# A change to a kernel

A Trainium2 kernel in raw Bass. Each change is traced through the code before it is run; then its result is given, and at the end why.

## The inputs

From the reference program:

~~~python
D_MODEL = 1024
BATCH = 1
SEQ = 4096
DEPTH = 1
CHUNK = 64
N_MIXERS = 4
HEAD_DIM = 64
W_MIX = D_MODEL
N_HEADS = W_MIX // HEAD_DIM
N_KV_HEADS = 4
KV_W = N_KV_HEADS * HEAD_DIM
SWA_WINDOW = 128
SWA_PREV_CHUNKS = SWA_WINDOW // CHUNK - 1
CHUNK_PREV = 8
REL_CLIP = 128
CONV_WIDTH = 3
N_MEM = 256
MEM_HEADS = 4
MEM_HEAD_DIM = 128
MEM_W = MEM_HEADS * MEM_HEAD_DIM
BRANCH_W = W_MIX + MEM_W
DECAY_LORA = 64
ICLR_LORA = 64
RWKV_HEADS = N_HEADS
RWKV_HEAD_DIM = HEAD_DIM
GN_EPS = 64e-5
NORM_EPS = 1e-6
NEG_INF = -1e30
P_A = 3 * W_MIX
P_B = W_MIX + 2 * KV_W
P_C = 3 * W_MIX
P_D = 3 * W_MIX + DECAY_LORA + ICLR_LORA
P_MIX = (P_A, P_B, P_C, P_D)
kernel_name = 'interleaved_chunk_causal_hybrid_trunk'
_drawn_inputs = setup_inputs
def setup_inputs(seed: int = 0) -> dict:
    key = jax.random.key(seed)
    ks = jax.random.split(key, 26)
    f32 = jnp.float32
    def nrm(k, shape, scale):
        return jax.random.normal(k, shape, f32) * scale
    n_a, n_b, n_c, n_d = _n_of(0), _n_of(1), _n_of(2), _n_of(3)
    extra = BRANCH_W + MEM_W
    return {
        'x': nrm(ks[0], (BATCH, SEQ, D_MODEL), 1.0),
        'mem': nrm(ks[1], (BATCH, N_MEM, D_MODEL), 1.0),
        'pre_norm': 1.0 + nrm(ks[2], (DEPTH, D_MODEL), 0.1),
        'post_norm': 1.0 + nrm(ks[3], (DEPTH, D_MODEL), 0.1),
        'mem_norm': 1.0 + nrm(ks[4], (DEPTH, D_MODEL), 0.1),
        'w_mem_kv': nrm(ks[5], (DEPTH, D_MODEL, 2 * MEM_W), D_MODEL ** -0.5),
        'w_out': nrm(ks[6], (DEPTH, BRANCH_W, D_MODEL), BRANCH_W ** -0.5),
        'w_in_a': nrm(ks[7], (n_a, D_MODEL, P_A + extra), D_MODEL ** -0.5),
        'conv_a': nrm(ks[8], (n_a, CONV_WIDTH, W_MIX), CONV_WIDTH ** -0.5),
        'w_in_b': nrm(ks[9], (n_b, D_MODEL, P_B + extra), D_MODEL ** -0.5),
        'sinks_b': nrm(ks[10], (n_b, N_HEADS), 1.0),
        'w_in_c': nrm(ks[11], (n_c, D_MODEL, P_C + extra), D_MODEL ** -0.5),
        'relbias_c': nrm(ks[12], (n_c, N_HEADS, 2 * REL_CLIP + 1), 0.5),
        'w_in_d': nrm(ks[13], (n_d, D_MODEL, P_D + extra), D_MODEL ** -0.5),
        'mu_d': jax.random.uniform(ks[14], (n_d, P_D), f32, 0.0, 1.0),
        'w0_d': jax.random.uniform(ks[15], (n_d, W_MIX), f32, -2.0, 4.0),
        'w2_d': nrm(ks[16], (n_d, DECAY_LORA, W_MIX), DECAY_LORA ** -0.5),
        'a0_d': nrm(ks[17], (n_d, W_MIX), 0.5),
        'a2_d': nrm(ks[18], (n_d, ICLR_LORA, W_MIX), ICLR_LORA ** -0.5),
        'kk_d': 0.85 + nrm(ks[19], (n_d, W_MIX), 0.1),
        'ka_d': 1.0 + nrm(ks[20], (n_d, W_MIX), 0.1),
        'rk_d': nrm(ks[21], (n_d, W_MIX), 0.1),
        'lnw_d': 1.0 + nrm(ks[22], (n_d, W_MIX), 0.1),
        'lnb_d': nrm(ks[23], (n_d, W_MIX), 0.02),
    }
def setup_inputs(seed=0):
    import zlib
    import numpy as np
    out = dict(_drawn_inputs(seed))
    spreads = {}
    factors = {'mem_norm': 7.083}
    for name, (base, spread) in spreads.items():
        noise = np.random.default_rng([zlib.crc32(name.encode()), seed]).standard_normal(out[name].shape)
        drawn = base * np.exp(spread * noise) if base else spread * noise
        out[name] = __import__('jax').numpy.asarray(drawn.astype(out[name].dtype))
    for name, factor in factors.items():
        out[name] = (out[name] * factor).astype(out[name].dtype)
    return out
~~~

## The kernel

This version passes the check below. Parts that the changes do not touch are left out, as marked.

~~~python
from contextlib import ExitStack
import concourse.bass as bass
from concourse import mybir
P = 128
D = 1024
SEQ = 4096
TILE = 512
NT = SEQ // TILE
SUB = TILE // P
KT = D // P
CH = D // P
CONV = 3
HALO = CONV - 1
MH = 4
HD = 128
NM = 256
MT = NM // P
# ... lines 18 to 23 stand in the diff
PAIR_BLOCKS = 2 * HEAD_BLOCKS
IN_BLOCKS = MH * HEAD_BLOCKS
OUT_BLOCKS = BT * D // BLOCK
TILE_BLOCKS = IN_BLOCKS + OUT_BLOCKS
AHEAD = 3
RAW = 2
RING = AHEAD + 1
# ... lines 31 to 39 stand in the diff
    ALU = mybir.AluOpType
    ACT = mybir.ActivationFunctionType
    AX = mybir.AxisListType
    ds = bass.ds
    with ExitStack() as ctx:
        def sb(name, shape, dt=f32):
            return ctx.enter_context(nc.sbuf_tensor(name, [P] + list(shape), dt))
        def sem(name):
            return ctx.enter_context(nc.semaphore(name))
        w_raw = sb("w_raw", [RAW, BLOCK])
        w_hi = sb("w_hi", [RING, BLOCK], f32r)
        w_lo = sb("w_lo", [RING, BLOCK], f32r)
        h_hi = sb("h_hi", [KT, TILE], f32r)
        h_lo = sb("h_lo", [KT, TILE], f32r)
        g_hi = sb("g_hi", [BT, TILE], f32r)
        g_lo = sb("g_lo", [BT, TILE], f32r)
        k_hi = sb("k_hi", [MH, NM], f32r)
        k_lo = sb("k_lo", [MH, NM], f32r)
        v_hi = sb("v_hi", [MT, MH * HD], f32r)
        v_lo = sb("v_lo", [MT, MH * HD], f32r)
        vh_hi = sb("vh_hi", [MT, HD], f32r)
        vh_lo = sb("vh_lo", [MT, HD], f32r)
        q_hi = sb("q_hi", [TILE], f32r)
# ... lines 63 to 87 stand in the diff
        yrs = sb("yrs", [SUB])
        rmax = sb("rmax", [SUB])
        nmax = sb("nmax", [SUB])
        rsum = sb("rsum", [SUB])
        rinv = sb("rinv", [SUB])
        psum = ctx.enter_context(nc.psum_tensor("banks", [P, 8, HALF], f32))
# ... lines 94 to 118 stand in the diff
        q_hi_done = sem("q_hi_done")
        q_lo_done = sem("q_lo_done")
# ... lines 121 to 126 left out
        turned_done = sem("turned_done")
        pt_hi_done = sem("pt_hi_done")
        pt_lo_done = sem("pt_lo_done")
        pv_done = sem("pv_done")
        c_done = sem("c_done")
        halo_in = sem("halo_in")
        z_done = sem("z_done")
# ... lines 134 to 137 left out
        b_used = sem("b_used")
        silu_done = sem("silu_done")
        gated = sem("gated")
        g_hi_done = sem("g_hi_done")
        g_lo_done = sem("g_lo_done")
        y_left_done = sem("y_left_done")
        y_right_done = sem("y_right_done")
        ysq_done = sem("ysq_done")
# ... lines 146 to 148 left out
        y_scaled = sem("y_scaled")
        y_final = sem("y_final")
        block = ctx.enter_context(nc.Block())
        def per_tile(i):
            return len(range(i, SUB, RES))
        def flat(ap):
            return ap.rearrange("p a b -> p (a b)")
        @block.sync
# ... lines 157 to 162 stand in the diff
                load(m, m % RAW, blocks[m])
            with sp.Fori(0, NT) as t:
                with sp.Fori(0, TILE_BLOCKS // RAW) as pair:
                    for i in range(RAW):
                        m = NKV + t * TILE_BLOCKS + pair * RAW + i
                        sp.wait_ge(w_lo_done, m - RAW + 1)
                        src = blocks[ds(NKV + pair * RAW + i, 1), :, :].rearrange("a p n -> p (a n)")
# ... lines 170 to 187 stand in the diff
                pool.dma_start(x_res[:, s % RES, :], x[ds((t * SUB + s) * P, P), :]).then_inc(x_res_dma[s % RES], 16)
            def tile(t, more):
# ... lines 190 to 199 stand in the diff
                    pool.dma_start(out[ds((t * SUB + s) * P, P), :], x_res[:, s % RES, :]).then_inc(out_dma[s % RES], 16)
                    if s + RES < SUB:
                        pool.wait_ge(out_dma[s], (t * 2 + 1) * 16)
                        pool.sem_inc(pool_passed, 1)
# ... lines 204 to 210 stand in the diff
        @block.scalar
        def _(act):
            def hi_of(m_half, m, slot):
# ... lines 214 to 257 stand in the diff
            def head_step(t, hp, i):
                h = t * MH + hp * 2 + i
                j = h * 2
                n = NKV + t * TILE_BLOCKS + hp * PAIR_BLOCKS + i * HEAD_BLOCKS
                half = NKV // 2 + t * (TILE_BLOCKS // 2) + hp * (PAIR_BLOCKS // 2) + i * (HEAD_BLOCKS // 2)
                def ahead(p):
                    a = i * HEAD_BLOCKS + p + AHEAD
# ... lines 265 to 271 stand in the diff
                def hi_of_gated(item, dst):
                    act.wait_ge(gated, CREDIT + h * 3 + item + 1)
                    nc.scalar.activation(dst, mix[:], ACT.Copy).then_inc(g_hi_done, 1)
                ahead(Q)
                came(Q)
                nc.scalar.activation(q_hi[:], psum[:, 0, :], ACT.Copy).then_inc(q_hi_done, 1)
                ahead(C0)
                came(C0)
                act.wait_ge(z_done, CREDIT + j)
# ... lines 281 to 286 stand in the diff
                for s in range(SUB):
# ... lines 288 to 334 stand in the diff
                        act.wait_ge(y_right_done, t * (SUB - 1) + s + 1)
# ... lines 336 to 342 stand in the diff
            with act.Fori(0, NT - 1) as t:
                with act.Fori(0, MH // 2) as hp:
# ... lines 345 to 347 left out
            with act.Fori(0, MH // 2) as hp:
                for i in range(2):
                    head_step(NT - 1, hp, i)
            out_step(NT - 1, False)
        @block.vector
        def _(dve):
            def lo_of(m, slot):
# ... lines 355 to 397 stand in the diff
                def ahead(p):
                    a = i * HEAD_BLOCKS + p + AHEAD
                    lo_of(n + p + AHEAD, a % RING)
                def came(p):
                    dve.wait_ge(blocks_done, n + p + 1)
                def make_z(p, jj):
                    j = h * 2 + jj
                    own = hp * 4 + i * 2 + jj
                    halo = flat(z_halo[:, ds(own, 1), :])
                    dve.wait_ge(b_used, CREDIT + j)
                    nc.vector.tensor_scalar(z[:, 0:HALO], halo, 1.0, None, ALU.mult).then_inc(halo_in, 1)
                    came(p)
                    dve.wait_ge(c_done, j + 1)
                    nc.vector.tensor_tensor(z[:, HALO:], psum[:, 2, :], c_sb[:], ALU.mult).then_inc(z_done, 1)
                    dve.wait_ge(halo_in, j + 1)
                    dve.wait_ge(z_done, CREDIT + j + 1)
                    nc.vector.tensor_scalar(halo, z[:, TILE:TILE + HALO], 1.0, None, ALU.mult).then_inc(halo_out, 1)
                def convolve(p, jj):
# ... lines 416 to 418 left out
                    dve.wait_ge(g_lo_done, CREDIT + h * 3 + jj)
                    nc.vector.tensor_scalar(mix[:], z[:, 2:2 + TILE], w[:, 2:3], None, ALU.mult).then_inc(tap2_done, 1)
                    dve.wait_ge(tap2_done, j + 1)
                    nc.vector.scalar_tensor_tensor(out=mix[:], in0=z[:, 1:1 + TILE], scalar=w[:, 1:2], in1=mix[:],
                                                   op0=ALU.mult, op1=ALU.add).then_inc(tap1_done, 1)
                    dve.wait_ge(tap1_done, j + 1)
                    nc.vector.scalar_tensor_tensor(out=mix[:], in0=z[:, 0:TILE], scalar=w[:, 0:1], in1=mix[:],
                                                   op0=ALU.mult, op1=ALU.add).then_inc(tap0_done, 1)
                    came(p)
                    dve.wait_ge(tap0_done, j + 1)
                    nc.vector.tensor_tensor(mix[:], psum[:, 3, :], mix[:], ALU.mult).then_inc(b_used, 1)
                def gate_it(item, silu_n, src, at):
                    dve.wait_ge(silu_done, silu_n)
                    nc.vector.tensor_tensor(mix[:], src, silu[:], ALU.mult).then_inc(gated, 1)
                    dve.wait_ge(g_hi_done, h * 3 + item + 1)
                    nc.vector.tensor_tensor(flat(g_lo[:, ds(at, 1), :]), mix[:],
                                            flat(g_hi[:, ds(at, 1), :]).bitcast(f32), ALU.subtract).then_inc(g_lo_done, 1)
                ahead(Q)
                dve.wait_ge(q_hi_done, h + 1)
                nc.vector.tensor_tensor(q_lo[:], psum[:, 0, :], q_hi[:].bitcast(f32), ALU.subtract).then_inc(q_lo_done, 1)
                ahead(C0)
                for src, dst in ((v_hi, vh_hi), (v_lo, vh_lo)):
                    nc.vector.tensor_scalar(dst[:], src[:, :, ds((hp * 2 + i) * HD, HD)].bitcast(f32), 1.0, None,
# ... lines 442 to 452 stand in the diff
                dve.wait_ge(rinv_done, h + 1)
# ... lines 454 to 469 stand in the diff
                gate_it(1, CREDIT + h * 3 + 2, mix[:], hp * 4 + i * 2 + 1)
                ahead(MG)
                dve.wait_ge(pv_done, h + 1)
                dve.wait_ge(g_lo_done, CREDIT + h * 3 + 2)
# ... lines 474 to 515 stand in the diff
                        head_step(t, hp, i)
                out_step(t, True)
            with dve.Fori(0, MH // 2) as hp:
                for i in range(2):
                    head_step(NT - 1, hp, i)
            out_step(NT - 1, False)
        @block.tensor
        def _(pe):
            def product(dst, left, right, first, last):
                (a, b), (c, d) = left, right
# ... lines 526 to 549 stand in the diff
                    pe.wait_ge(kv_lo_done, MT)
                for kk in range(2):
                    k = (m - MH) * 2 + kk
                    for a in range(MT):
                        rows = [u[:, k, a * P:(a + 1) * P] for u in (g_hi, g_lo)]
                        w = [u[:, m % RING, kk * HALF:(kk + 1) * HALF] for u in (w_hi, w_lo)]
# ... lines 556 to 562 stand in the diff
                n = NKV + t * TILE_BLOCKS + hp * PAIR_BLOCKS + i * HEAD_BLOCKS
                def project(p, bank):
                    slot = (i * HEAD_BLOCKS + p) % RING
                    pe.wait_ge(w_lo_done, n + p + 1)
                    for k in range(KT):
# ... lines 568 to 578 stand in the diff
                head = hp * 2 + i
                keys = [flat(a[:, ds(head, 1), :]) for a in (k_hi, k_lo)]
# ... lines 581 to 615 stand in the diff
                    if not right:
                        step = t * MH + (b if b < MH else MH - 1)
                        pe.wait_ge(g_lo_done, CREDIT + step * 3 + (2 if b < MH else 3))
                    for kk in range(2):
                        k = 2 * b + kk
# ... lines 621 to 643 stand in the diff
                        head_step(t, hp, i)
                out_step(t, True)
            with pe.Fori(0, MH // 2) as hp:
                for i in range(2):
                    head_step(NT - 1, hp, i)
            out_step(NT - 1, False)
def kernel(**inputs):
# ... lines 651 to 662 left out
    order += [wide_block(w_kv, k, MH * HD) for k in range(0, KT, 2)]
    for h in range(MH):
        order.append(proj_block(w_in, q_col + h * P))
        for j in (2 * h, 2 * h + 1):
            order += [proj_block(w_in, col + j * P) for col in (c_col, u_col, b_col, gate_col)]
# ... lines 668 to 681 stand in the diff
    nc = bacc.Bacc("TRN2", target_bir_lowering=False, num_devices=1)
    arrays, args = {}, []
    for name, a in ins.items():
        arrays[f"in_{name}"] = np.ascontiguousarray(a)
# ... lines 686 to 690 left out
~~~

## The check

Each version is built for the chip and then run in the instruction-level simulator with its race detector on. The run must end, and the outputs must be finite and agree with the reference within bounds. A version can fail by a data race, a semaphore race, a deadlock, NaN or inf, wrong values, a read of memory that it has not written, or a refusal by the build. The simulator fills memory that was never written with NaN and refuses most reads of bytes that still belong to an earlier tile.

## Change 1, to the kernel above

~~~diff
--- before.py
+++ after.py
@@ -18,6 +18,8 @@
 BR = D + MH * HD
 BT = BR // P
 HALF = 512
+PAIRS = KT // 2
+MPAIRS = 2
 BLOCK = 1024
 NKV = 2 * MH * HD * D // (P * BLOCK)
 HEAD_BLOCKS = 2 + 2 * 4
@@ -31,9 +33,9 @@
 RES = 3
 EPS = 1e-6
 SCALE = HD ** -0.5
-CREDIT = 1
+CREDIT = 2
 Q, C0, U0, B0, G0, C1, U1, B1, G1, MG = range(HEAD_BLOCKS)
-def trunk(nc, x, mem, pre_g, post_g, mem_g, conv, blocks, out):
+def trunk(nc, x, x_t, mem, in_gains, post_g, conv, blocks, out):
     f32 = mybir.dt.float32
     f32r = mybir.dt.float32r
     bf16 = mybir.dt.bfloat16
@@ -63,25 +65,26 @@
         q_lo = sb("q_lo", [TILE], f32r)
         pt_hi = sb("pt_hi", [MT, TILE], f32r)
         pt_lo = sb("pt_lo", [MT, TILE], f32r)
-        x_in = sb("x_in", [SUB, D])
+        x_in = sb("x_in", [KT, TILE])
         x_res = sb("x_res", [RES, D])
-        pre_gain = sb("pre_gain", [D])
+        mem_in = x_res[:, 0:2, :].rearrange("p a (k m) -> p (a k) m", m=NM)
+        gains = sb("gains", [2, KT])
         post_gain = sb("post_gain", [D])
         y_left = sb("y_left", [SUB, HALF])
         probs = y_left[:, 0:2, :].rearrange("p a (b m) -> p (a b) m", b=2)
-        mem_gain = y_left[:, 2:4, :].rearrange("p a b -> p (a b)")
+        squares = y_left[:].rearrange("p a b -> p (a b)")
+        sq_sum = sb("sq_sum", [2 * TILE])
+        rs_all = sb("rs_all", [TILE])
+        ones = sb("ones", [P])
         conv_w = sb("conv_w", [CH, CONV])
         z_halo = sb("z_halo", [CH, HALO])
         z = sb("z", [HALO + TILE])
         c_sb = sb("c_sb", [TILE])
         mix = sb("mix", [TILE])
         silu = sb("silu", [TILE])
-        junk = sb("junk", [D], bf16)
+        junk = sb("junk", [HALF], bf16)
         ident = sb("ident", [P])
         eps = sb("eps", [1])
-        sq = sb("sq", [SUB])
-        sd = sb("sd", [SUB])
-        rs = sb("rs", [SUB])
         ysq = sb("ysq", [2, SUB])
         yss = sb("yss", [SUB])
         ysd = sb("ysd", [SUB])
@@ -94,25 +97,27 @@
         scores = psum[:, 4:6, :].rearrange("p a (b m) -> p (a b) m", b=2)
         probs_t = psum[:, 6:8, :]
         mem_o = psum[:, 4, :]
-        def turned(s):
-            return psum[:, 4 + 2 * (s % 2):6 + 2 * (s % 2), :].rearrange("p a (b n) -> p (a b) n", b=4)
+        token_sums = psum[:, 5, :]
         w_in_dma = [sem(f"w_in_dma{i}") for i in range(RAW)]
-        x_in_dma = [sem(f"x_in_dma{i}") for i in range(SUB)]
+        x_in_dma = sem("x_in_dma")
         x_res_dma = [sem(f"x_res_dma{i}") for i in range(RES)]
         out_dma = [sem(f"out_dma{i}") for i in range(RES)]
-        gain_dma = sem("gain_dma")
+        mem_dma = sem("mem_dma")
+        gains_dma = sem("gains_dma")
+        post_dma = sem("post_dma")
         consts_set = sem("consts_set")
         pool_passed = sem("pool_passed")
         w_hi_done = sem("w_hi_done")
         w_lo_done = sem("w_lo_done")
         blocks_done = sem("blocks_done")
         sq_done = sem("sq_done")
+        sq_added = sem("sq_added")
+        sums_done = sem("sums_done")
         sd_done = sem("sd_done")
         rs_done = sem("rs_done")
-        rows_normed = sem("rows_normed")
-        rows_turned = sem("rows_turned")
-        rows_hi = sem("rows_hi")
-        rows_lo = sem("rows_lo")
+        normed = sem("normed")
+        h_hi_done = sem("h_hi_done")
+        h_lo_done = sem("h_lo_done")
         kv_hi_done = sem("kv_hi_done")
         kv_lo_done = sem("kv_lo_done")
         vh_done = sem("vh_done")
@@ -157,6 +162,7 @@
         def _(sp):
             def load(m, slot, src):
                 sp.dma_start(w_raw[:, slot, :], src).then_inc(w_in_dma[slot], 16)
+            sp.dma_start(mem_in, mem).then_inc(mem_dma, 16)
             for m in range(NKV):
                 if m >= RAW:
                     sp.wait_ge(w_lo_done, m - RAW + 1)
@@ -170,18 +176,15 @@
                         load(m, i, src)
         @block.gpsimd
         def _(pool):
-            pool.dma_start(x_res[:, 0, :], mem[0:P, :]).then_inc(x_res_dma[0], 16)
-            pool.dma_start(x_res[:, 1, :], mem[P:2 * P, :]).then_inc(x_res_dma[1], 16)
-            pool.dma_start(mem_gain, mem_g).then_inc(gain_dma, 16)
-            for s in range(SUB):
-                pool.dma_start(x_in[:, s, :], x[s * P:(s + 1) * P, :]).then_inc(x_in_dma[s], 16)
-            pool.dma_start(pre_gain[:], pre_g).then_inc(gain_dma, 16)
-            pool.dma_start(post_gain[:], post_g).then_inc(gain_dma, 16)
-            pool.dma_start(conv_w[:], conv).then_inc(gain_dma, 16)
-            pool.memset(ident[:], 0.0).then_inc(consts_set, 1)
+            pool.dma_start(gains[:], in_gains).then_inc(gains_dma, 16)
+            pool.dma_start(x_in[:], x_t[0]).then_inc(x_in_dma, 16)
+            pool.dma_start(conv_w[:], conv).then_inc(post_dma, 16)
+            pool.dma_start(post_gain[:], post_g).then_inc(post_dma, 16)
+            pool.memset(ones[:], 1.0).then_inc(consts_set, 1)
             pool.memset(eps[:], EPS).then_inc(consts_set, 1)
             pool.memset(z_halo[:], 0.0).then_inc(consts_set, 1)
-            pool.wait_ge(consts_set, 3)
+            pool.memset(ident[:], 0.0).then_inc(consts_set, 1)
+            pool.wait_ge(consts_set, 4)
             pool.affine_select(out=ident[:], in_=ident[:], compare_op=ALU.not_equal, fill=1.0, base=0,
                                pattern=[[-1, P]], channel_multiplier=1).then_inc(consts_set, 1)
             def load_residual(t, s):
@@ -190,10 +193,9 @@
                 for s in range(RES):
                     load_residual(t, s)
                 if more:
-                    for s in range(SUB):
-                        pool.wait_ge(rows_turned, MT + t * SUB + s + 1)
-                        pool.sem_inc(pool_passed, 1)
-                        pool.dma_start(x_in[:, s, :], x[ds(((t + 1) * SUB + s) * P, P), :]).then_inc(x_in_dma[s], 16)
+                    pool.wait_ge(h_lo_done, MPAIRS + (t + 1) * PAIRS)
+                    pool.sem_inc(pool_passed, 1)
+                    pool.dma_start(x_in[:], x_t[ds(t + 1, 1)].rearrange("a p k n -> p (a k) n")).then_inc(x_in_dma, 16)
                 for s in range(SUB):
                     pool.wait_ge(y_final, CREDIT + t * SUB + s + 1)
                     pool.sem_inc(pool_passed, 1)
@@ -204,7 +206,7 @@
                         load_residual(t, s + RES)
                 for i in range(RES):
                     pool.wait_ge(out_dma[i], (t + 1) * per_tile(i) * 16)
-            pool.wait_ge(rows_turned, MT)
+            pool.wait_ge(h_lo_done, MPAIRS)
             with pool.Fori(0, NT - 1) as t:
                 tile(t, True)
             tile(NT - 1, False)
@@ -214,44 +216,43 @@
                 act.wait_ge(w_in_dma[slot % RAW], (m_half + 1) * 16)
                 act.wait_ge(blocks_done, m - RING + 1)
                 nc.scalar.activation(w_hi[:, slot, :], w_raw[:, slot % RAW, :], ACT.Copy).then_inc(w_hi_done, 1)
-            def rows_hi_of(r, s, dst):
-                act.wait_ge(rows_turned, r + 1)
-                nc.scalar.activation(dst, turned(s), ACT.Copy).then_inc(rows_hi, 1)
+            def square(which, src):
+                act.wait_ge(sq_added, which)
+                nc.scalar.activation(squares, flat(src), ACT.Square).then_inc(sq_done, 1)
+            def root(nth, dst, src):
+                act.wait_ge(sums_done, nth)
+                nc.scalar.activation(dst, src, ACT.Sqrt, scale=1.0 / D, bias=eps[:]).then_inc(sd_done, 1)
+            def hi_of_pair(tile, a):
+                act.wait_ge(normed, (tile + 1) * KT + 2 * a + 2)
+                nc.scalar.activation(h_hi[:, 2 * a:2 * a + 2, :], x_in[:, 2 * a:2 * a + 2, :], ACT.Copy).then_inc(h_hi_done, 1)
+            def first_hi(m):
+                act.wait_ge(w_in_dma[m % RAW], (m // RAW + 1) * 16)
+                if m >= RING:
+                    act.wait_ge(blocks_done, m - RING + 1)
+                nc.scalar.activation(w_hi[:, m % RING, :], w_raw[:, m % RAW, :], ACT.Copy).then_inc(w_hi_done, 1)
             act.sem_inc(silu_done, CREDIT)
-            act.wait_ge(consts_set, 4)
-            sq_n = 0
-            for s in range(MT):
-                act.wait_ge(x_res_dma[s], 16)
-                if sq_n:
-                    act.wait_ge(sq_done, sq_n)
-                nc.scalar.activation(junk[:], x_res[:, s, :], ACT.Square, accum_out=sq[:, s:s + 1]).then_inc(sq_done, 1)
-                sq_n += 1
-            act.wait_ge(sq_done, sq_n)
-            nc.scalar.activation(sd[:, 0:MT], sq[:, 0:MT], ACT.Sqrt, scale=1.0 / D, bias=eps[:]).then_inc(sd_done, 1)
+            act.wait_ge(mem_dma, 16)
+            nc.scalar.activation(squares, flat(mem_in), ACT.Square).then_inc(sq_done, 1)
+            act.wait_ge(consts_set, 5)
+            root(1, rs_all[:, 0:NM], token_sums[:, 0:NM])
             for m in range(AHEAD):
-                act.wait_ge(w_in_dma[m % RAW], (m // RAW + 1) * 16)
-                nc.scalar.activation(w_hi[:, m, :], w_raw[:, m % RAW, :], ACT.Copy).then_inc(w_hi_done, 1)
-            for s in range(MT):
-                rows_hi_of(s, s, g_hi[:, 0:KT, s * P:(s + 1) * P])
-            act.wait_ge(rs_done, 1)
-            for s in range(SUB):
-                act.wait_ge(x_in_dma[s], 16)
-                act.wait_ge(sq_done, sq_n)
-                nc.scalar.activation(junk[:], x_in[:, s, :], ACT.Square, accum_out=sq[:, s:s + 1]).then_inc(sq_done, 1)
-                sq_n += 1
-            act.wait_ge(sq_done, sq_n)
-            nc.scalar.activation(sd[:], sq[:], ACT.Sqrt, scale=1.0 / D, bias=eps[:]).then_inc(sd_done, 1)
-            for s in range(SUB):
-                rows_hi_of(MT + s, s, h_hi[:, :, s * P:(s + 1) * P])
+                first_hi(m)
+            for a in range(MPAIRS):
+                ks = slice(a * KT // 2, (a + 1) * KT // 2)
+                act.wait_ge(normed, (a + 1) * KT // 2)
+                nc.scalar.activation(g_hi[:, ks, 0:NM], mem_in[:, ks, :], ACT.Copy).then_inc(h_hi_done, 1)
+            act.wait_ge(x_in_dma, 16)
+            square(3, x_in[:, 0:KT // 2, :])
+            square(4, x_in[:, KT // 2:, :])
             for m in range(NKV):
-                n = m + AHEAD
-                act.wait_ge(w_in_dma[n % RAW], (n // RAW + 1) * 16)
-                if n >= RING:
-                    act.wait_ge(blocks_done, n - RING + 1)
-                nc.scalar.activation(w_hi[:, n % RING, :], w_raw[:, n % RAW, :], ACT.Copy).then_inc(w_hi_done, 1)
+                first_hi(m + AHEAD)
                 if 1 <= m <= MH:
                     act.wait_ge(blocks_done, m)
                     nc.scalar.activation(k_hi[:, m - 1, :], psum[:, m - 1, 0:NM], ACT.Copy).then_inc(kv_hi_done, 1)
+                if m == MH - 1:
+                    root(2, rs_all[:], token_sums)
+                if m >= MH:
+                    hi_of_pair(0, m - MH)
             act.wait_ge(blocks_done, NKV)
             for m in range(MT):
                 nc.scalar.activation(v_hi[:, m, :], psum[:, m, :], ACT.Copy).then_inc(kv_hi_done, 1)
@@ -265,7 +266,7 @@
                     hi_of(half + (p + AHEAD) // 2, n + p + AHEAD, a % RING)
                 def came(p):
                     act.wait_ge(blocks_done, n + p + 1)
-                def gate(p, bank, jj, item):
+                def gate(p, bank, item):
                     came(p)
                     act.wait_ge(gated, CREDIT + h * 3 + item)
                     nc.scalar.activation(silu[:], psum[:, bank, :], ACT.Silu).then_inc(silu_done, 1)
@@ -281,6 +282,7 @@
                 nc.scalar.activation(c_sb[:], psum[:, 1, :], ACT.Copy).then_inc(c_done, 1)
                 ahead(U0)
                 ahead(B0)
+                ahead(G0)
                 act.wait_ge(nmax_done, h + 1)
                 if i == 0:
                     act.wait_ge(y_final, CREDIT + t * SUB)
@@ -288,47 +290,45 @@
                     op = nc.scalar.activation(probs[:, s, :], scores[:, s, :], ACT.Exp, scale=SCALE,
                                               bias=nmax[:, s:s + 1], accum_out=rsum[:, s:s + 1])
                     op.then_inc(exp_done, 1)
-                ahead(G0)
-                gate(G0, 0, 0, 0)
+                gate(G0, 0, 0)
                 ahead(C1)
-                act.wait_ge(turned_done, h + 1)
-                nc.scalar.activation(flat(pt_hi[:]), flat(probs_t), ACT.Copy).then_inc(pt_hi_done, 1)
                 hi_of_gated(0, flat(g_hi[:, ds(hp * 4 + i * 2, 1), :]))
                 came(C1)
                 act.wait_ge(z_done, CREDIT + j + 1)
                 nc.scalar.activation(c_sb[:], psum[:, 1, :], ACT.Copy).then_inc(c_done, 1)
                 ahead(U1)
                 ahead(B1)
+                act.wait_ge(turned_done, h + 1)
+                nc.scalar.activation(flat(pt_hi[:]), flat(probs_t), ACT.Copy).then_inc(pt_hi_done, 1)
                 ahead(G1)
-                gate(G1, 0, 1, 1)
+                gate(G1, 0, 1)
                 ahead(MG)
                 hi_of_gated(1, flat(g_hi[:, ds(hp * 4 + i * 2 + 1, 1), :]))
-                gate(MG, 1, 2, 2)
+                gate(MG, 3, 2)
                 hi_of_gated(2, flat(g_hi[:, ds(hp * 2 + i + CH, 1), :]))
             def out_step(t, more):
                 n = NKV + t * TILE_BLOCKS + IN_BLOCKS
                 half = NKV // 2 + t * (TILE_BLOCKS // 2) + IN_BLOCKS // 2
-                r = MT + (t + 1) * SUB
-                if more:
-                    for s in range(SUB):
-                        act.wait_ge(x_in_dma[s], (t + 2) * 16)
-                        act.wait_ge(sq_done, r + s)
-                        nc.scalar.activation(junk[:], x_in[:, s, :], ACT.Square, accum_out=sq[:, s:s + 1]).then_inc(sq_done, 1)
-                    act.wait_ge(sq_done, r + SUB)
-                    nc.scalar.activation(sd[:], sq[:], ACT.Sqrt, scale=1.0 / D, bias=eps[:]).then_inc(sd_done, 1)
+                nth = t + 1
                 for p in range(OUT_BLOCKS):
                     if more or p + AHEAD < OUT_BLOCKS:
                         hi_of(half + (p + AHEAD) // 2, n + p + AHEAD, (p + AHEAD) % RING)
-                    if more and 2 <= p < 2 + SUB:
-                        s = p - 2
-                        rows_hi_of(r + s, s, h_hi[:, :, s * P:(s + 1) * P])
+                    if more and p == 0:
+                        act.wait_ge(x_in_dma, (nth + 1) * 16)
+                        act.wait_ge(turned_done, (t + 1) * MH)
+                        square(3 + nth * 4, x_in[:, 0:KT // 2, :])
+                    if more and p == 1:
+                        square(4 + nth * 4, x_in[:, KT // 2:, :])
+                    if more and p == 4:
+                        root(nth + 2, rs_all[:], token_sums)
+                    if more and 5 <= p < 5 + PAIRS:
+                        hi_of_pair(nth, p - 5)
                     if p == OUT_BLOCKS // 2:
                         act.wait_ge(blocks_done, n + p)
                         for s in range(SUB):
-                            nc.scalar.activation(y_left[:, s, :], psum[:, s, :], ACT.Copy).then_inc(y_left_done, 1)
-                        for s in range(SUB):
-                            act.wait_ge(ysq_done, t * 2 * SUB + s) if s else None
-                            nc.scalar.activation(junk[:, 0:HALF], psum[:, s, :], ACT.Square,
+                            if s:
+                                act.wait_ge(ysq_done, t * 2 * SUB + s)
+                            nc.scalar.activation(junk[:], psum[:, s, :], ACT.Square,
                                                  accum_out=ysq[:, 0, s:s + 1]).then_inc(ysq_done, 1)
                 for s in range(SUB):
                     if s < SUB - 1:
@@ -336,7 +336,7 @@
                     else:
                         act.wait_ge(blocks_done, n + OUT_BLOCKS)
                     act.wait_ge(ysq_done, t * 2 * SUB + SUB + s)
-                    nc.scalar.activation(junk[:, 0:HALF], psum[:, 4 + s, :], ACT.Square,
+                    nc.scalar.activation(junk[:], psum[:, 4 + s, :], ACT.Square,
                                          accum_out=ysq[:, 1, s:s + 1]).then_inc(ysq_done, 1)
                 act.wait_ge(yss_done, t + 1)
                 nc.scalar.activation(ysd[:], yss[:], ACT.Sqrt, scale=1.0 / D, bias=eps[:]).then_inc(ysd_done, 1)
@@ -355,43 +355,69 @@
                 dve.wait_ge(w_hi_done, m + 1)
                 nc.vector.tensor_tensor(w_lo[:, slot, :], w_raw[:, slot % RAW, :], w_hi[:, slot, :].bitcast(f32),
                                         ALU.subtract).then_inc(w_lo_done, 1)
-            def rows_lo_of(r, s, hi, lo):
-                dve.wait_ge(rows_hi, r + 1)
-                nc.vector.tensor_tensor(lo, turned(s), hi.bitcast(f32), ALU.subtract).then_inc(rows_lo, 1)
-            def norm_rows(s, rows, gain):
-                nc.vector.scalar_tensor_tensor(out=rows, in0=rows, scalar=rs[:, s:s + 1], in1=gain,
-                                               op0=ALU.mult, op1=ALU.mult).then_inc(rows_normed, 1)
+            def inverse(nth, n):
+                dve.wait_ge(sd_done, nth)
+                nc.vector.reciprocal(rs_all[:, 0:n], rs_all[:, 0:n]).then_inc(rs_done, 1)
+                dve.wait_ge(rs_done, nth)
+            def norm(rows, k, which, n):
+                nc.vector.scalar_tensor_tensor(out=rows[:, k, :], in0=rows[:, k, :], scalar=gains[:, which, k:k + 1],
+                                               in1=rs_all[:, 0:n], op0=ALU.mult, op1=ALU.mult).then_inc(normed, 1)
+            def lo_of_pair(tile, a):
+                dve.wait_ge(h_hi_done, MPAIRS + tile * PAIRS + a + 1)
+                ks = slice(2 * a, 2 * a + 2)
+                nc.vector.tensor_tensor(h_lo[:, ks, :], x_in[:, ks, :], h_hi[:, ks, :].bitcast(f32),
+                                        ALU.subtract).then_inc(h_lo_done, 1)
+            def add_squares(tile, half):
+                before = 3 + tile * 4
+                dve.wait_ge(sq_done, 1 + tile * 2 + half + 1)
+                if not half:
+                    dve.wait_ge(sq_added, before)
+                    nc.vector.tensor_tensor(sq_sum[:], squares[:, 0:2 * TILE], squares[:, 2 * TILE:], ALU.add).then_inc(sq_added, 1)
+                    return
+                for i in range(2):
+                    dve.wait_ge(sq_added, before + 1 + i)
+                    nc.vector.tensor_tensor(sq_sum[:], squares[:, i * 2 * TILE:(i + 1) * 2 * TILE], sq_sum[:],
+                                            ALU.add).then_inc(sq_added, 1)
+                dve.wait_ge(sq_added, before + 3)
+                nc.vector.tensor_tensor(sq_sum[:, 0:TILE], sq_sum[:, 0:TILE], sq_sum[:, TILE:], ALU.add).then_inc(sq_added, 1)
             for credited in (z_done, b_used, gated, g_lo_done, y_final):
                 dve.sem_inc(credited, CREDIT)
-            dve.wait_ge(sd_done, 1)
-            nc.vector.reciprocal(rs[:, 0:MT], sd[:, 0:MT]).then_inc(rs_done, 1)
-            dve.wait_ge(gain_dma, 64)
-            dve.wait_ge(rs_done, 1)
-            for s in range(MT):
-                norm_rows(s, x_res[:, s, :], mem_gain)
+            dve.wait_ge(sq_done, 1)
+            nc.vector.tensor_tensor(sq_sum[:], squares[:, 0:4 * NM], squares[:, 4 * NM:], ALU.add).then_inc(sq_added, 1)
+            for i, n in ((1, 2 * NM), (2, NM)):
+                dve.wait_ge(sq_added, i)
+                nc.vector.tensor_tensor(sq_sum[:, 0:n], sq_sum[:, 0:n], sq_sum[:, n:2 * n], ALU.add).then_inc(sq_added, 1)
+            dve.wait_ge(gains_dma, 16)
+            inverse(1, NM)
+            for k in range(KT):
+                norm(mem_in, k, 1, NM)
             for m in range(AHEAD):
                 lo_of(m, m)
-            for s in range(MT):
-                rows_lo_of(s, s, g_hi[:, 0:KT, s * P:(s + 1) * P], g_lo[:, 0:KT, s * P:(s + 1) * P])
-            dve.wait_ge(sd_done, 2)
-            dve.wait_ge(rows_normed, MT)
-            nc.vector.reciprocal(rs[:], sd[:]).then_inc(rs_done, 1)
-            dve.wait_ge(rs_done, 2)
-            for s in range(SUB):
-                norm_rows(s, x_in[:, s, :], pre_gain[:])
-            for s in range(SUB):
-                rows_lo_of(MT + s, s, h_hi[:, :, s * P:(s + 1) * P], h_lo[:, :, s * P:(s + 1) * P])
+            for a in range(MPAIRS):
+                ks = slice(a * KT // 2, (a + 1) * KT // 2)
+                dve.wait_ge(h_hi_done, a + 1)
+                nc.vector.tensor_tensor(g_lo[:, ks, 0:NM], mem_in[:, ks, :], g_hi[:, ks, 0:NM].bitcast(f32),
+                                        ALU.subtract).then_inc(h_lo_done, 1)
+            add_squares(0, 0)
+            add_squares(0, 1)
             for m in range(NKV):
                 lo_of(m + AHEAD, (m + AHEAD) % RING)
                 if 1 <= m <= MH:
                     dve.wait_ge(kv_hi_done, m)
                     nc.vector.tensor_tensor(k_lo[:, m - 1, :], psum[:, m - 1, 0:NM], k_hi[:, m - 1, :].bitcast(f32),
                                             ALU.subtract).then_inc(kv_lo_done, 1)
+                if m == MH - 1:
+                    inverse(2, TILE)
+                if m >= MH:
+                    for k in (2 * (m - MH), 2 * (m - MH) + 1):
+                        norm(x_in, k, 0, TILE)
+                    lo_of_pair(0, m - MH)
             for m in range(MT):
                 dve.wait_ge(kv_hi_done, MH + m + 1)
                 nc.vector.tensor_tensor(v_lo[:, m, :], psum[:, m, :], v_hi[:, m, :].bitcast(f32),
                                         ALU.subtract).then_inc(kv_lo_done, 1)
             dve.wait_ge(kv_lo_done, MH + MT)
+            dve.wait_ge(post_dma, 32)
             def head_step(t, hp, i):
                 h = t * MH + hp * 2 + i
                 n = NKV + t * TILE_BLOCKS + hp * PAIR_BLOCKS + i * HEAD_BLOCKS
@@ -442,11 +468,12 @@
                                             ALU.mult).then_inc(vh_done, 1)
                 ahead(U0)
                 make_z(U0, 0)
+                ahead(B0)
                 dve.wait_ge(scores_done, h + 1)
                 nc.vector.tensor_reduce(rmax[:], scores, AX.X, ALU.max).then_inc(rmax_done, 1)
                 dve.wait_ge(rmax_done, h + 1)
                 nc.vector.tensor_scalar(nmax[:], rmax[:], -SCALE, None, ALU.mult).then_inc(nmax_done, 1)
-                ahead(B0)
+                ahead(G0)
                 convolve(B0, 0)
                 dve.wait_ge(exp_done, (h + 1) * SUB)
                 nc.vector.reciprocal(rinv[:], rsum[:]).then_inc(rinv_done, 1)
@@ -454,16 +481,15 @@
                 for s in range(SUB):
                     nc.vector.tensor_scalar(probs[:, s, :], probs[:, s, :], rinv[:, s:s + 1], None,
                                             ALU.mult).then_inc(probs_done, 1)
-                ahead(G0)
+                ahead(C1)
                 dve.wait_ge(b_used, CREDIT + h * 2 + 1)
                 gate_it(0, CREDIT + h * 3 + 1, mix[:], hp * 4 + i * 2)
-                ahead(C1)
+                ahead(U1)
+                make_z(U1, 1)
+                ahead(B1)
                 dve.wait_ge(pt_hi_done, h + 1)
                 nc.vector.tensor_tensor(flat(pt_lo[:]), flat(probs_t), flat(pt_hi[:]).bitcast(f32),
                                         ALU.subtract).then_inc(pt_lo_done, 1)
-                ahead(U1)
-                make_z(U1, 1)
-                ahead(B1)
                 convolve(B1, 1)
                 ahead(G1)
                 dve.wait_ge(b_used, CREDIT + h * 2 + 2)
@@ -474,42 +500,40 @@
                 gate_it(2, CREDIT + h * 3 + 3, mem_o, hp * 2 + i + CH)
             def out_step(t, more):
                 n = NKV + t * TILE_BLOCKS + IN_BLOCKS
-                r = MT + (t + 1) * SUB
+                nth = t + 1
                 for p in range(OUT_BLOCKS):
                     if more or p + AHEAD < OUT_BLOCKS:
                         lo_of(n + p + AHEAD, (p + AHEAD) % RING)
-                    if more and p == 0:
-                        dve.wait_ge(sd_done, t + 3)
-                        nc.vector.reciprocal(rs[:], sd[:]).then_inc(rs_done, 1)
-                        dve.wait_ge(rs_done, t + 3)
                     if more and p < 2:
-                        for s in (2 * p, 2 * p + 1):
-                            norm_rows(s, x_in[:, s, :], pre_gain[:])
-                    if more and 2 <= p < 2 + SUB:
-                        s = p - 2
-                        rows_lo_of(r + s, s, h_hi[:, :, s * P:(s + 1) * P], h_lo[:, :, s * P:(s + 1) * P])
+                        add_squares(nth, p)
+                    if more and p == 4:
+                        inverse(nth + 2, TILE)
+                    if more and 5 <= p < 5 + PAIRS:
+                        for k in (2 * (p - 5), 2 * (p - 5) + 1):
+                            norm(x_in, k, 0, TILE)
+                        lo_of_pair(nth, p - 5)
+                    if p == OUT_BLOCKS // 2:
+                        for s in range(SUB):
+                            dve.wait_ge(ysq_done, t * 2 * SUB + s + 1)
+                            nc.vector.tensor_tensor(y_left[:, s, :], psum[:, s, :], post_gain[:, 0:HALF],
+                                                    ALU.mult).then_inc(y_left_done, 1)
                 dve.wait_ge(ysq_done, (t + 1) * 2 * SUB)
                 nc.vector.tensor_tensor(yss[:], ysq[:, 0, :], ysq[:, 1, :], ALU.add).then_inc(yss_done, 1)
                 dve.wait_ge(ysd_done, t + 1)
                 nc.vector.reciprocal(yrs[:], ysd[:]).then_inc(yrs_done, 1)
                 dve.wait_ge(yrs_done, t + 1)
-                def scale_y(s):
-                    for half, src in ((0, y_left[:, s, :]), (1, psum[:, 4 + s, :])):
-                        nc.vector.scalar_tensor_tensor(
-                            out=src, in0=src, scalar=yrs[:, s:s + 1], in1=post_gain[:, half * HALF:(half + 1) * HALF],
-                            op0=ALU.mult, op1=ALU.mult).then_inc(y_scaled, 1)
-                def add_x(s):
+                for s in range(SUB):
                     i = s % RES
-                    before = 1 if i < MT else 0
-                    dve.wait_ge(x_res_dma[i], (before + t * per_tile(i) + s // RES + 1) * 16)
-                    for half, src in ((0, y_left[:, s, :]), (1, psum[:, 4 + s, :])):
-                        dve.wait_ge(y_scaled, (t * SUB + s) * 2 + half + 1)
-                        cols = x_res[:, i, half * HALF:(half + 1) * HALF]
-                        op = nc.vector.tensor_tensor(cols, src, cols, ALU.add)
-                    op.then_inc(y_final, 1)
-                for s in range(SUB):
-                    scale_y(s)
-                    add_x(s)
+                    left, right = x_res[:, i, 0:HALF], x_res[:, i, HALF:]
+                    y_right = psum[:, 4 + s, :]
+                    nc.vector.scalar_tensor_tensor(out=y_right, in0=y_right, scalar=yrs[:, s:s + 1],
+                                                   in1=post_gain[:, HALF:], op0=ALU.mult, op1=ALU.mult).then_inc(y_scaled, 1)
+                    dve.wait_ge(x_res_dma[i], (t * per_tile(i) + s // RES + 1) * 16)
+                    dve.wait_ge(y_left_done, t * SUB + s + 1)
+                    nc.vector.scalar_tensor_tensor(out=left, in0=y_left[:, s, :], scalar=yrs[:, s:s + 1], in1=left,
+                                                   op0=ALU.mult, op1=ALU.add)
+                    dve.wait_ge(y_scaled, t * SUB + s + 1)
+                    nc.vector.tensor_tensor(right, y_right, right, ALU.add).then_inc(y_final, 1)
             with dve.Fori(0, NT - 1) as t:
                 with dve.Fori(0, MH // 2) as hp:
                     for i in range(2):
@@ -526,24 +550,19 @@
                 nc.tensor.matmul(dst, a, c, start=first, stop=False)
                 nc.tensor.matmul(dst, a, d, start=False, stop=False)
                 return nc.tensor.matmul(dst, b, c, start=False, stop=last)
-            def turn_rows(s, rows):
-                for k in range(KT):
-                    op = nc.tensor.transpose(turned(s)[:, k, :], rows[:, k * P:(k + 1) * P], ident[:])
-                op.then_inc(rows_turned, 1)
-            pe.wait_ge(consts_set, 4)
-            for s in range(MT):
-                pe.wait_ge(rows_normed, s + 1)
-                turn_rows(s, x_res[:, s, :])
-            for s in range(SUB):
-                pe.wait_ge(rows_normed, MT + s + 1)
-                pe.wait_ge(rows_lo, s + 1)
-                turn_rows(s, x_in[:, s, :])
+            def sum_tokens(n, count):
+                pe.wait_ge(sq_added, count)
+                nc.tensor.matmul(token_sums[:, 0:n], ones[:], sq_sum[:, 0:n], start=True, stop=True).then_inc(sums_done, 1)
+            pe.wait_ge(consts_set, 5)
+            sum_tokens(NM, 3)
+            pe.wait_ge(h_lo_done, MPAIRS)
             for m in range(MH):
                 pe.wait_ge(w_lo_done, m + 1)
                 for k in range(KT):
                     w = [a[:, m % RING, k * P:(k + 1) * P] for a in (w_hi, w_lo)]
                     op = product(psum[:, m, 0:NM], w, [a[:, k, 0:NM] for a in (g_hi, g_lo)], k == 0, k == KT - 1)
                 op.then_inc(blocks_done, 1)
+            sum_tokens(TILE, 3 + 4)
             for m in range(MH, NKV):
                 pe.wait_ge(w_lo_done, m + 1)
                 if m == MH:
@@ -556,7 +575,7 @@
                         op = product(psum[:, a, :], rows, w, k == 0, k == KT - 1)
                 op.then_inc(blocks_done, 1)
             pe.wait_ge(kv_lo_done, MH + MT)
-            pe.wait_ge(rows_lo, MT + SUB)
+            pe.wait_ge(h_lo_done, MPAIRS + PAIRS)
             def head_step(t, hp, i):
                 h = t * MH + hp * 2 + i
                 j = h * 2
@@ -568,11 +587,13 @@
                         w = [a[:, slot, k * P:(k + 1) * P] for a in (w_hi, w_lo)]
                         op = product(psum[:, bank, :], w, [a[:, k, :] for a in (h_hi, h_lo)], k == 0, k == KT - 1)
                     op.then_inc(blocks_done, 1)
-                pe.wait_ge(silu_done, CREDIT + h * 3)
+                pe.wait_ge(silu_done, CREDIT + h * 3 - 1)
                 project(Q, 0)
                 project(C0, 1)
                 pe.wait_ge(z_done, CREDIT + j)
                 project(U0, 2)
+                pe.wait_ge(silu_done, CREDIT + h * 3)
+                project(B0, 3)
                 pe.wait_ge(q_lo_done, h + 1)
                 pe.wait_ge(g_lo_done, CREDIT + h * 3)
                 pe.wait_ge(y_final, CREDIT + t * SUB)
@@ -581,35 +602,33 @@
                 for s in range(SUB):
                     op = product(scores[:, s, :], [a[:, s * P:(s + 1) * P] for a in (q_hi, q_lo)], keys, True, True)
                 op.then_inc(scores_done, 1)
-                pe.wait_ge(b_used, CREDIT + j)
-                project(B0, 3)
                 project(G0, 0)
+                pe.wait_ge(c_done, j + 1)
+                project(C1, 1)
+                pe.wait_ge(z_done, CREDIT + j + 1)
+                project(U1, 2)
                 pe.wait_ge(probs_done, (h + 1) * SUB)
                 for s in range(SUB):
                     for a in range(MT):
                         op = nc.tensor.transpose(probs_t[:, a, s * P:(s + 1) * P], probs[:, s, a * P:(a + 1) * P], ident[:])
                 op.then_inc(turned_done, 1)
-                pe.wait_ge(c_done, j + 1)
-                project(C1, 1)
-                pe.wait_ge(z_done, CREDIT + j + 1)
-                project(U1, 2)
+                pe.wait_ge(b_used, CREDIT + j + 1)
+                project(B1, 3)
+                pe.wait_ge(silu_done, CREDIT + h * 3 + 1)
+                project(G1, 0)
                 pe.wait_ge(pt_lo_done, h + 1)
                 pe.wait_ge(vh_done, (h + 1) * 2)
                 for a in range(MT):
                     op = product(mem_o, [u[:, a, :] for u in (vh_hi, vh_lo)], [u[:, a, :] for u in (pt_hi, pt_lo)],
                                  a == 0, a == MT - 1)
                 op.then_inc(pv_done, 1)
-                pe.wait_ge(b_used, CREDIT + j + 1)
-                project(B1, 3)
-                pe.wait_ge(silu_done, CREDIT + h * 3 + 1)
-                project(G1, 0)
-                pe.wait_ge(c_done, j + 2)
-                project(MG, 1)
+                pe.wait_ge(b_used, CREDIT + j + 2)
+                project(MG, 3)
             def out_step(t, more):
                 n = NKV + t * TILE_BLOCKS + IN_BLOCKS
-                r = MT + (t + 1) * SUB
-                pe.wait_ge(silu_done, CREDIT + (t + 1) * MH * 3)
-                pe.wait_ge(b_used, CREDIT + (t + 1) * CH)
+                nth = t + 1
+                pe.wait_ge(silu_done, CREDIT + (t + 1) * MH * 3 - 1)
+                pe.wait_ge(z_done, CREDIT + (t + 1) * CH)
                 for p in range(OUT_BLOCKS):
                     right, b = divmod(p, OUT_BLOCKS // 2)
                     pe.wait_ge(w_lo_done, n + p + 1)
@@ -621,23 +640,20 @@
                         for s in range(SUB):
                             g = [a[:, k, s * P:(s + 1) * P] for a in (g_hi, g_lo)]
                             w = [a[:, p % RING, kk * HALF:(kk + 1) * HALF] for a in (w_hi, w_lo)]
-                            if p == OUT_BLOCKS // 2 and kk == 0 and more:
-                                if s % 2 == 0:
-                                    pe.wait_ge(rows_lo, r + 3 + s // 2)
+                            if k == 0 and not right and s == SUB - 1:
+                                pe.wait_ge(silu_done, CREDIT + (t + 1) * MH * 3)
+                            if k == 0 and right and s == 1 and more:
+                                pe.wait_ge(sd_done, nth + 2)
                             op = product(psum[:, 4 * right + s, :], g, w, k == 0, k == BT - 1)
                             if right and k == BT - 1 and s < SUB - 1:
                                 op.then_inc(y_right_done, 1)
                     op.then_inc(blocks_done, 1)
-                    if more and 1 <= p <= SUB:
-                        s = p - 1
-                        pe.wait_ge(rows_normed, r + s + 1)
-                        if s < 2:
-                            pe.wait_ge(g_lo_done, CREDIT + (t + 1) * MH * 3)
-                        else:
-                            pe.wait_ge(rows_lo, r + s - 1)
-                        turn_rows(s, x_in[:, s, :])
+                    if more and p == 3:
+                        sum_tokens(TILE, 3 + (nth + 1) * 4)
                 pe.wait_ge(y_left_done, (t + 1) * SUB)
                 pe.wait_ge(ysq_done, t * 2 * SUB + SUB)
+                if more:
+                    pe.wait_ge(h_lo_done, MPAIRS + (nth + 1) * PAIRS)
             with pe.Fori(0, NT - 1) as t:
                 with pe.Fori(0, MH // 2) as hp:
                     for i in range(2):
@@ -668,14 +684,12 @@
         order.append(proj_block(w_in, gate_col + D + h * P))
     for col in (0, HALF):
         order += [wide_block(w_out, k, col) for k in range(0, BT, 2)]
-    def on_all(row):
-        return np.repeat(np.asarray(row).reshape(1, D), P, axis=0)
     ins = {
         "x": np.asarray(inputs["x"])[0],
-        "mem": np.asarray(inputs["mem"])[0],
-        "pre_g": on_all(inputs["pre_norm"]),
-        "post_g": on_all(inputs["post_norm"]),
-        "mem_g": on_all(inputs["mem_norm"]),
+        "x_t": np.asarray(inputs["x"])[0].reshape(NT, TILE, KT, P).transpose(0, 3, 2, 1),
+        "mem": np.asarray(inputs["mem"])[0].reshape(NM, KT, P).transpose(2, 1, 0),
+        "in_gains": np.stack([np.asarray(inputs[g])[0].reshape(KT, P).T for g in ("pre_norm", "mem_norm")], axis=1),
+        "post_g": np.repeat(np.asarray(inputs["post_norm"]).reshape(1, D), P, axis=0),
         "conv": np.asarray(inputs["conv_a"])[0].reshape(CONV, CH, P).transpose(2, 1, 0),
         "blocks": np.stack(order),
     }
~~~

### Trace

1. Hunks in order.
   - Constants: `PAIRS` = 4, `MPAIRS` = 2, `CREDIT` 1 to 2. New arguments `x_t`, `in_gains`.
   - Buffers: `x_in` becomes [8,512], `mem_in` is a view of `x_res`, `squares` a view of `y_left`. `gains`, `sq_sum`, `rs_all` and `ones` are new. `pre_gain`, `sq`, `sd`, `rs` go. `junk` is halved.
   - PSUM: `token_sums` is bank 5; `turned` goes.
   - Semaphores: one `x_in_dma`; `mem_dma`, `gains_dma`, `post_dma`, `sq_added`, `sums_done`, `normed`, `h_hi_done`, `h_lo_done`.
   - SP loads mem; Pool loads transposed x once per tile.
   - ACT, DVE, PE: norms by squares, a matmul with ones, Sqrt, reciprocal.
   - Head: B0 before the scores, transposes after U1, B1 and G1 before pv, MG in bank 3.
   - Out step: DVE evacuates `y_left` with the gain; the y loop is rewritten.
   - Host arrays are re-laid.

2. Host shapes. `x_t` is [8,128,8,512], so `x_t[0]` fits `x_in`. `mem` is [128,8,256]; `mem_in` merges a (stride 1024) and k (4 of stride 256), giving [128,8,256]. `in_gains` is [128,2,8], pre at 0 and mem at 1; the calls `norm(mem_in, k, 1, NM)` and `norm(x_in, k, 0, TILE)` agree. Channel k*128+p sits on partition p, as the old transposes gave.

3. Space, as growth meets a nearly full memory. Large tensors in KiB: w 40, h 32, g 48, k and v 16, vh 2, q 4, pt 8, x_in 16, x_res 12, post_gain 4, y_left 8, sq_sum 4, rs_all 2, ones 0.5, z 2, c_sb/mix/silu 6, junk 1, ident 0.5. That is 206 KiB, or 210,944 B. Small ones: gains 64, conv_w 96, z_halo 64, z tail 8, eps 4, ysq 32, seven of 16: 380 B. The sum is 211,324 B against the 212,992 B (208 KiB) that the Trainium skill's SBUF page calls usable. It fits with about 1.6 KB left, less padding.

4. Does the square reduction count correctly? Mem: squares 2048 = 8*256; adds halve 2048, 1024, 512 to 256, `sq_added` 3. Tile 0: `square(3)` waits 3. Half 0 adds 1024+1024 (4). `square(4)` waits 4, so DVE has read the first half. Half 1 waits 4, then 5, then 6, ending at 7; `sum_tokens(TILE, 3 + 4)` waits 7. Tile 1: `before` is 7, end 11 = 3+2*4. `sq_done` waits are 2, 3, then 4, 5, matching one increment for mem and two per tile. The first half-1 add uses squares 0:1024 and the second 1024:2048: every k enters once.

5. Can `sq_sum` be overwritten under PE's read? Before `add_squares(0,0)` DVE passed `dve.wait_ge(sd_done, nth)` in `inverse(1)`, and that Sqrt waited `sums_done`. Before a later tile's adds DVE has passed the previous tile's inverse: `inverse(2, TILE)` for tile 1, then the previous out step's `inverse(nth + 2, TILE)`.

6. `rs_all`: Sqrt writes, reciprocal works in place after `sd_done`, the norms follow `rs_done`. Root 2 overwriting while mem norms read? ACT has waited `normed` 8 for a=1. Next tile: `hi_of_pair(0,3)` waited 16. Only then can ACT reach the next root.

7. Preamble progress. `first_hi(2)` needs `w_in_dma[0]` at 32, hence `w_lo_done` 1; DVE gets there after the mem norms, which need root 1, issued earlier on ACT. At m=3 ACT waits for `sums_done` 2, after K block 3; that block needs `w_lo_done` 4, given by DVE at m=0. At m=4 ACT takes `first_hi(7)` (blocks 4), `hi_of_pair(0,0)` needs normed 10, DVE norms k=0,1 then waits `h_hi_done` 3. At m=7 `first_hi(10)` needs blocks 7. PE's `h_lo_done` wait of 6 is met. No cycle.

8. Mem view against residual loads: Pool waits `h_lo_done, MPAIRS` before tile 0, after the last reads of `mem_in`. `x_res_dma` now counts from zero and `before` is dropped: s=3 at t=0 waits 32, the second load in slot 0. Correct.

9. Bank reuse in the head.
   - Bank 0: Q waits silu 3h-1 done, G1 of the previous head. G0 follows `q_lo_done`; G1 follows silu 3h+1.
   - Bank 1: C1 waits `c_done` j+1. The `c_done, j + 2` wait went. Is C0 of the next head open? It waits for G1's silu, which ACT runs after copying C1, and the ScalarE queue is strict FIFO with one datapath; also `z_done` of U1 follows `c_done`, and PE's MG wait on `b_used` j+2 follows that z. Ordered by semaphores.
   - Bank 2: `z_done` waits before U0 and U1.
   - Bank 3: B0 waits silu 3h (MG read), B1 `b_used` j+1, MG `b_used` j+2.
   - Bank 4: pv follows `probs_done`; the next scores wait `g_lo_done` 3h. Banks 6-7: PE passed `pt_lo_done`.

10. Could the reordered head lock? Block p needs `w_lo` from `ahead(p-3)`; `ahead(p)` on ACT needs block p-1 done. ACT's `ahead(G0)` needs B0; PE does B0 before the scores with weights from `ahead(Q)`. B1 needs `ahead(C1)`, after gate G0, both before `turned_done` on ACT; DVE reaches it after the probs. `ahead(B1)` needs U1, which precedes the transposes. `ahead(G1)` needs B1, after the transposes that ACT has by then consumed; DVE waits `pt_hi_done` before `convolve(B1, 1)`. MG needs `ahead(B1)`. It runs through.

11. Credits: at h=0 the Q wait is 1, met by the initial 2. All printed waits on the credited semaphores carry `CREDIT`.

12. Out step, t=0. ACT p=0 overwrites `squares`, which is `probs`: it waits `turned_done` 4. `sum_tokens` at p=3 writes bank 5, whose scores were consumed before `probs_done`. Right half s=1 at p=6 waits `sd_done` 3; ACT gives it at p=4 after `hi_of` needing blocks n+4. The banks of p=0: 0 by silu -1, 1 through G1, 2 by `z_done`, 3 by the full silu wait at s=3; right bank 4 by the `g_lo_done` +3 wait at b=4.

13. `y_left` written by DVE at p=6: its own reads of `squares` completed at the `sq_added, before + 3` wait. Does it share a bank with ACT's Square? DVE waits `ysq_done` s+1, so ACT has left bank s. PE's next tile waits `y_left_done` and `ysq_done`. On the last tile the `probs` transposes are done, through `pt_hi_done`.

14. `h_hi` rewritten at p=5..8: ACT saw MG's block; DVE saw its silu. `x_in`: DVE norms after `sq_done`; Pool reloads after `h_lo_done` 6 for t=0, and only one load is in flight. PE ends on `h_lo_done` 10.

15. Final loop. `left` = `y_left`*yrs + x, with the post gain already in. It has no increment, and only the right add raises `y_final`; both are VectorE, strict FIFO, with a `y_scaled` wait between. `right` waits its own scaling. Each instruction has one PSUM input at most.

16. First reads: `ones` and `ident` by `consts_set` 5; `eps` too; `z_halo` reaches DVE through that ACT wait and `sd_done`; `gains` by 16; `conv_w` and `post_gain` by 32, the full sum of two DMAs.

17. Weighing: no fault was found. The riskiest new access is the reuse of `y_left` as squares, probabilities and output, closed by `act.wait_ge(turned_done, (t + 1) * MH)` and the `sq_added` waits. Residual risk: SBUF space and the unmarked left add. The forecast is that the version passes.

Verdict before the run: it passes the check (chance of passing: 83 in 100).

### Result

The version passed the check.

## Why change 1 passed

A near version failed with a data race:

~~~text
PsumBankConflict: PSUM bank conflict (core 0): DVE READ(banks) and the earlier Activation READ(banks) both use PSUM bank 0, partitions 0-31, and nothing orders them: the earlier instruction is Activation instruction #137 and engine DVE is only synchronized with Activation instructions through #136.
Prior Instruction I-714 : ACT Activation wait:S[blocks_done]>=R[Activation_tmp_705] out=[dt.bfloat16@junk_set:[[512, 128], [1, 512]], dt.float32@ysq_set:[[8, 128], [1, 1]]] in=[dt.float32@banks_set:[[4096, 128], [1, 512]], 0, 1, 0] func=ActivationFunctionType.Square  update:S[ysq_done]++1
[cut]
~~~

From that version to this one:

~~~diff
--- before.py
+++ after.py
@@ -514,6 +514,6 @@
                         lo_of_pair(nth, p - 5)
                     if p == OUT_BLOCKS // 2:
-                        dve.wait_ge(blocks_done, n + p)
                         for s in range(SUB):
+                            dve.wait_ge(ysq_done, t * 2 * SUB + s + 1)
                             nc.vector.tensor_tensor(y_left[:, s, :], psum[:, s, :], post_gain[:, 0:HALF],
                                                     ALU.mult).then_inc(y_left_done, 1)
~~~

The easiest place to break was the left half in `out_step`. ACT squares bank s with `nc.scalar.activation(junk[:], psum[:, s, :], ACT.Square`, and this change moves the evacuation of the same bank to DVE: `nc.vector.tensor_tensor(y_left[:, s, :], psum[:, s, :], post_gain[:, 0:HALF]`. Both become ready on the same PE result.

The PSUM page decides the case: two different engines on one bank and quadrant at once collide, reads against reads included. The line that keeps it right is `dve.wait_ge(ysq_done, t * 2 * SUB + s + 1)`, inside the loop over s. DVE therefore enters bank s only after ACT's Square of bank s has completed.

The near version had `dve.wait_ge(blocks_done, n + p)` once before the loop. That orders DVE after PE, as ACT's own `act.wait_ge(blocks_done, n + p)` orders ACT, but it does not order the two against each other. The message names this pair: a DVE READ of bank 0 and an Activation READ, with the Activation being the Square that writes `junk` and `ysq` and increments `ysq_done`. DVE was synchronised only through Activation #136; the Square is #137. On a chip (not run), the PSUM page gives an error status and wrong read data for such an overlap.

The trace in hindsight. The forecast was right. Step 13 decided it: "DVE waits `ysq_done` s+1, so ACT has left bank s" names the very wait whose absence failed the near version. Step 17 ranked the `y_left` reuse as riskier than this bank sharing.

Step 10 has two false counts by its own rule that block p needs `ahead(p-3)`. "B1 needs `ahead(C1)`": B1 is 7, so it needs `ahead(G0)`. "MG needs `ahead(B1)`": MG is 9, so it needs `ahead(U1)`. Both true calls come earlier, so the conclusion stands.

Step 15 closes the unmarked left add on strict FIFO; the `y_scaled` wait does not cover that add. The pass settles that for the checker only; the space doubt is settled by the build.

To carry over. When a change moves a PSUM evacuation to another engine, check that the new reader waits for the other engine's last access to that bank, even a read, and not only for the matmul that filled it.
